# A change to a kernel

A Trainium2 kernel in raw Bass. Each change is traced through the code before it is run; then its result is given, and at the end why.

## The inputs

From the reference program:

~~~python
D_MODEL = 1024
BATCH = 1
SEQ = 512
DEPTH = 2
DEC_BATCH = 8
DEC_SEQ = 1
PAST_LEN = 512
PAGE_SIZE = 128
N_EVEN = (DEPTH + 1) // 2
N_ODD = DEPTH // 2
POOL_WIDTH = D_MODEL // 2
POOL_WINDOWS = (2, 4, 8, 16)
POOL_GROUP = POOL_WIDTH // len(POOL_WINDOWS)
POOL_BUF = max(POOL_WINDOWS) - 1
DIFF_HEADS = 4
DIFF_HALF = 64
DIFF_HEAD_DIM = 2 * DIFF_HALF
DIFF_WIDTH = DIFF_HEADS * DIFF_HEAD_DIM
Q_BLOCK = 128
EVEN_IN = POOL_WIDTH + 3 * DIFF_WIDTH
EVEN_MIX = POOL_WIDTH + DIFF_WIDTH
REL_BUCKETS = 32
REL_MAX_DIST = 128
GDN_HEADS = 8
GDN_DK = 128
GDN_DV = 128
GDN_CONV = 4
GDN_CHUNK = 64
GDN_QKV = GDN_HEADS * (2 * GDN_DK + GDN_DV)
ODD_IN = GDN_QKV + GDN_HEADS * GDN_DV + 2 * GDN_HEADS
D_FF = -(-8 * D_MODEL // (3 * 256)) * 256
EPS = 1e-6
kernel_name = 'hybrid_pool_diffattn_gdn_decode_step'
~~~

The reference program's inputs, by name, type and shape:

~~~text
x_prompt: float32 [1, 512, 1024]
x_sample: float32 [8, 1, 1024]
cache_k: float32 [40, 1, 128, 4, 128]
cache_v: float32 [40, 1, 128, 4, 128]
page_table: int32 [8, 4]
state_pool: float32 [1, 8, 15, 512]
state_conv: float32 [1, 8, 3, 3072]
state_delta: float32 [1, 8, 8, 128, 128]
norm_mix: float32 [2, 1024]
norm_ffn: float32 [2, 1024]
norm_final: float32 [1024]
rel_bias: float32 [32, 4]
w_in_even: float32 [1, 1024, 2048]
pool_w: float32 [1, 4, 128, 128]
pool_scale: float32 [1, 512]
lambda_q1: float32 [1, 64]
lambda_k1: float32 [1, 64]
lambda_q2: float32 [1, 64]
lambda_k2: float32 [1, 64]
subln_w: float32 [1, 128]
w_out_even: float32 [1, 1024, 1024]
w_in_odd: float32 [1, 1024, 4112]
conv_w: float32 [1, 4, 3072]
a_log: float32 [1, 8]
dt_bias: float32 [1, 8]
o_norm: float32 [1, 128]
w_out_odd: float32 [1, 1024, 1024]
w_gate_up: float32 [2, 1024, 5632]
w_down: float32 [2, 2816, 1024]
~~~

## The kernel

This version passes the check below. Parts that the changes do not touch are left out, as marked.

~~~python
import concourse.bass as bass
from concourse import mybir
from contextlib import ExitStack
D, SEQ, NDEC, PAST, PAGE = 1024, 512, 8, 512, 128
T = SEQ + NDEC
CH = T // 2
KD = D // 128
H0, HALF = 4, 64
PW = (2, 4, 8, 16)
DFF = 2816
KF = DFF // 128
HG = 8
OUT1_CALLS = (4, 5, 8, 10, 12, 15, 16)
NPG = PAST // PAGE
WS = 64.0
EPS = 1e-6
LAM0 = 0.2
NEG = -1e30
# ... lines 19 to 21 left out
UNIT = KF * 128
PHASES = (("in0", 8, 2, KD * 256), ("out0", 4, 2, KD * 256), ("gu0", 22, 2, KD * 256), ("dn0", 8, 1, UNIT),
          ("in1", 16, 2, KD * 256), ("out1", 4, 2, KD * 256), ("gu1", 22, 2, KD * 256), ("dn1", 8, 1, UNIT))
FIRST_UNIT, FIRST_TILE, WORDS = {}, {}, []
# ... lines 26 to 30 left out
UNITS = _u
# ... lines 32 to 40 left out
P_MIX, P_FFN, P_FIN, P_POOL, P_SUB, P_ONORM, P_N = 0, 16, 32, 40, 44, 45, 46
def hybrid_trunk(nc, xT, w_in0, w_out0, w_gu, w_dn, w_in1, w_out1, params, convw, wab, gates, cache_k, cache_v, pages,
# ... lines 43 to 46 left out
    MUL, ADD, SUB, MAX, MIN = ALU.mult, ALU.add, ALU.subtract, ALU.max, ALU.min
    ctx = ExitStack()
    with ctx:
        def sb(name, shape, dt=f32):
            return ctx.enter_context(nc.sbuf_tensor(name, shape, dt))
        def sem(name):
            return ctx.enter_context(nc.semaphore(name))
        hT = sb("hT", [128, KD, T])
# ... lines 55 to 59 left out
        rstd = sb("rstd", [128, T])
        sq = sb("sq", [128, 2, T])
        ssq = sb("ssq", [128, T])
        par = sb("par", [128, P_N])
        ident = sb("ident", [128, 128])
        ones = sb("ones", [128, 128])
        onesD = sb("onesD", [128, 128])
        onesH = sb("onesH", [128, 128])
        epsc = sb("epsc", [128, 3])
# ... lines 69 to 72 left out
        pm = [P[:, 2 * j:2 * j + 2, 0:CH] for j in range(2)]
        stat = P[:, 4:6, 0:CH]
# ... lines 75 to 149 left out
        gD, bD = (a2(64).rearrange("p (h b) -> p h b", h=HG) for _ in range(2))
# ... lines 151 to 165 left out
        fh = a1(KF * T, f16).rearrange("p (a t) -> p a t", t=T)
        fl = a1(KF * T, f16).rearrange("p (a t) -> p a t", t=T)
# ... lines 168 to 170 left out
        yf = arena[:, 2 * KF * T // 2:2 * KF * T // 2 + KD * T].rearrange("p (a t) -> p a t", t=T)
        scratch = nc.dram_tensor("bias_scratch", (4, 128 * SKEW), f32).ap()
        x_in, x2_in, c_in = sem("x_in"), sem("x2_in"), sem("c_in")
        kv_in = [sem(f"kv_in{i}") for i in range(NKV)]
        w_in = [sem(f"w_in{i}") for i in range(2)]
        consts = sem("consts")
        hi_ready, lo_ready = sem("hi_ready"), sem("lo_ready")
        mm_done, pm_free = sem("mm_done"), sem("pm_free")
        z_hi, z_lo, sq_ready, ssq_ready, stat_ready = (sem("z_hi"), sem("z_lo"),
                                                                sem("sq_ready"), sem("ssq_ready"), sem("stat_ready"))
# ... lines 181 to 187 stand in the diff
        vt_ps, vt_done = sem("vt_ps"), sem("vt_done")
        dq_ready, s_ready, s_read, nm_ready, exp_done, a_ready = (sem("dq_ready"), sem("s_ready"), sem("s_read"),
                                                                    sem("nm_ready"), sem("exp_done"), sem("a_ready"))
        at_ps, at_done, pv_done, o_evac = sem("at_ps"), sem("at_done"), sem("pv_done"), sem("o_evac")
        kv_used, dp_ready, comb_ready, ad_ps, ad_done = (sem("kv_used"), sem("dp_ready"),
                                                         sem("comb_ready"), sem("ad_ps"), sem("ad_done"))
        dec_o = sem("dec_o")
        d_ready, pool_ps, m_hi, m_lo = sem("d_ready"), sem("pool_ps"), sem("m_hi"), sem("m_lo")
        osq, ostat, oln, ors_ready, yn_ready = (sem("osq"), sem("ostat"), sem("oln"), sem("ors_ready"),
                                                sem("yn_ready"))
        dext = sem("dext")
        l1_in, l1_free, ab_split, ab_ps, ab_step, rows_ready, tok_ps, tok_done = (
            sem("l1_in"), sem("l1_free"), sem("ab_split"), sem("ab_ps"), sem("ab_step"), sem("rows_ready"),
            sem("tok_ps"), sem("tok_done"))
        conv_done, tail_done, convd_done, csilu = (sem("conv_done"), sem("tail_done"), sem("convd_done"),
                                                   sem("csilu"))
        nsq, nstat, nln, nrs, nq = sem("nsq"), sem("nstat"), sem("nln"), sem("nrs"), sem("nq")
        head_done = {e: sem(f"head_{e}") for e in HEAD_TILES}
        S = {n: head_done[e] for e, tiles in HEAD_TILES.items() for n in tiles}
# ... lines 207 to 211 left out
        st_in = [sem(f"st_in{i}") for i in range(2)]
        st_out = [sem(f"st_out{i}") for i in range(2)]
        dprep, kqs_ps, du, du_ps, krow_s, urow_s, um_s, outer_ps, sdec, snew, zsilu = (
            sem("dprep"), sem("kqs_ps"), sem("du"), sem("du_ps"), sem("krow_s"),
            sem("urow_s"), sem("um_s"), sem("outer_ps"), sem("sdec"), sem("snew"), sem("zsilu"))
        o1sq, o1stat, o1ln, o1rs, yo, yz, m1_hi, m1_lo = (sem("o1sq"), sem("o1stat"), sem("o1ln"), sem("o1rs"),
                                                          sem("yo"), sem("yz"), sem("m1_hi"), sem("m1_lo"))
# ... lines 219 to 221 left out
        def paired(ap):
            return ap.rearrange("p (c n) -> p c n", c=2)
        @block.sync
        def _(sp):
            def weights(src, u, j, index, words):
                if not isinstance(u, int) or u >= 2:
                    sp.wait_ge(hi_ready, u - 1)
                    sp.wait_ge(lo_ready, u - 1)
                sp.dma_start(stage[:, j, 0:words], src[index].rearrange("a p n -> (a p) n")
                             if not isinstance(index, int) else src[index]).then_inc(w_in[j], 16)
            def stream(src, name, skip=0, until=None):
                base = FIRST_UNIT[name]
                n, words = [(c, w) for a, c, _, w in PHASES if a == name][0]
                with sp.Fori(skip // 2, (until or n) // 2) as i:
                    for j in range(2):
                        weights(src, base + 2 * i + j, j, bass.ds(2 * i + j, 1), words)
            sp.dma_start(par[:, :], params).then_inc(x_in, 16)
            sp.dma_start(hT[:, 0:4, :], xT[:, 0:4, :]).then_inc(x_in, 16)
            weights(w_in0, 0, 0, 0, WORDS[0])
            sp.dma_start(hT[:, 4:8, :], xT[:, 4:8, :]).then_inc(x2_in, 16)
# ... lines 242 to 272 left out
            sp.wait_ge(pm_free, FIRST_TILE["out0"])
# ... lines 274 to 281 left out
            stream(w_gu[0], "gu0", until=8)
            sp.wait_ge(pm_free, FIRST_TILE["gu0"])
# ... lines 284 to 304 left out
                sp.dma_start(o_ds[h], dS[:, h % 2, :]).then_inc(st_out[h % 2], 16)
                if h + 2 < HG:
                    sp.wait_ge(st_out[h % 2], 16 * (h // 2 + 1))
                    sp.dma_start(dS[:, h % 2, :], delta_state[h + 2]).then_inc(st_in[h % 2], 16)
            sp.wait_ge(convd_done, 2 * HG)
            sp.dma_start(o_ct, tail).then_inc(outs, 16)
            sp.dma_start(o_cs, cext).then_inc(outs, 16)
            sp.wait_ge(*G("s", 4 * HG))
            sp.dma_start(o_dp, sall).then_inc(outs, 16)
# ... lines 314 to 324 stand in the diff
                sp.wait_ge(st_out[j], 16 * NDEC // 2)
        @block.gpsimd
        def _(pool):
            steps = [0]
            def link(ins):
                steps[0] += 1
                ins.then_inc(pool_step, 1)
                pool.wait_ge(pool_step, steps[0])
# ... lines 333 to 336 left out
            nc.gpsimd.memset(onesD[:, :], 1.0 / D)
            nc.gpsimd.memset(onesH[:, :], 1.0 / 128)
            nc.gpsimd.memset(epsc[:, 0:1], EPS * WS * WS)
            nc.gpsimd.memset(epsc[:, 1:2], EPS)
            nc.gpsimd.memset(epsc[:, 2:3], EPS * 128)
            nc.gpsimd.memset(upad[:, :, 0:16], 0.0)
            nc.gpsimd.memset(qk2, 0.0)
            pool.nop().then_inc(consts, 1)
            pool.wait_ge(c_in, 16 * 8)
            for h in range(H0):
                link(nc.gpsimd.tensor_copy(tabB[0:33, h, :], tab[0:33, h:h + 1].to_broadcast([33, 128])))
            for m in range(2):
# ... lines 349 to 356 stand in the diff
                            pool.wait_ge(stat_ready, b)
                        ins = nc.gpsimd.tensor_copy(ssq[:, :], sq[:, 0, :])
                    else:
                        ins = nc.gpsimd.tensor_tensor(ssq[:, :], ssq[:, :], sq[:, k % 2, :], ADD)
                    ins.then_inc(ssq_ready, 1)
                    pool.wait_ge(ssq_ready, KD * b + k + 1)
            sum_squares(0)
            pool.wait_ge(strip_out, 16)
# ... lines 365 to 367 left out
            pool.wait_ge(pm_free, 4)
            for g, w in enumerate(PW):
                src = upad[:, g, 0:16 + SEQ]
                for l in range(g + 1):
                    s, lo = 1 << l, (2 << l) - 1
                    dst = win[:, l % 2, :]
                    link(nc.gpsimd.tensor_tensor(dst[:, lo:], src[:, lo:], src[:, lo - s:16 + SEQ - s], ADD))
# ... lines 375 to 387 left out
            sum_squares(1)
            def ffn_up(layer):
                name = f"gu{layer}"
                def body(i):
                    t = FIRST_TILE[name] + 4 * i
                    f = 2 * (11 * layer + i)
                    for j in range(2):
                        pool.wait_ge(silu_done, f + j + 1)
                        pool.wait_ge(pm_free, t + 2 + j + 1)
                        nc.gpsimd.tensor_tensor(gu[:, j, :], gt[:, j, :], ut[:, j, :], MUL).then_inc(prod_done, 1)
                    for j in range(2):
                        pool.wait_ge(f_hi, f + j + 1)
                        nc.gpsimd.tensor_tensor(fl[:, bass.ds(2 * i + j, 1), :], gu[:, j:j + 1, :],
                                                fh[:, bass.ds(2 * i + j, 1), :], SUB).then_inc(f_lo, 1)
# ... lines 402 to 405 left out
            sum_squares(2)
            pool.wait_ge(pm_free, FIRST_TILE["in1"])
# ... lines 408 to 410 left out
            def tail_of(h, kind):
                pool.wait_ge(pm_free, FIRST_TILE["in1"] + 4 * h + kind + 1)
                nc.gpsimd.tensor_copy(tail[:, 8 * kind + h, :], pre[:, (3 * h + kind) % 2, SEQ:SEQ + 11]
                                      ).then_inc(tail_done, 1)
            def decode_conv(h, kinds):
# ... lines 416 to 420 left out
                for i in range(4):
                    wt = cw[:, i, a].unsqueeze(2).to_broadcast([128, n, NDEC])
                    link(nc.gpsimd.tensor_tensor(dst if i == 0 else ctmp[:, 0:n, :], cext[:, a, :, i], wt, MUL))
                    if i > 0:
                        link(nc.gpsimd.tensor_tensor(dst, dst, ctmp[:, 0:n, :], ADD))
                pool.nop().then_inc(convd_done, 1)
            def square(h, kind):
# ... lines 428 to 431 left out
                nc.gpsimd.tensor_tensor(sq[:, kind, :], x, x, MUL).then_inc(nsq, 1)
# ... lines 433 to 494 left out
                    select_head(p)
                    tail_of(p, 2)
                    square(p, 0)
                    square(p, 1)
                    decode_conv(p, (2,))
                    normalize(p, 0)
                    normalize(p, 1)
            gate_out(HG - 1)
# ... lines 503 to 513 stand in the diff
                act.wait_ge(w_in[j], 16)
                nc.scalar.activation(wh[:, j, 0:words], stage[:, j, 0:words], ACT.Copy, scale=WS).then_inc(hi_ready, 1)
            def next_split(name, i, j):
                base, per = FIRST_UNIT[name], [p for a, _, p, _ in PHASES if a == name][0]
                if isinstance(i, int) and base + 2 * i + j + 2 >= UNITS:
                    return
                words = WORDS[base + 2 * i + j + 2] if isinstance(i, int) else WORDS[base + j + 2]
                act.wait_ge(w_in[j], 16 * (base // 2 + i + 2))
                act.wait_ge(mm_done, FIRST_TILE[name] + per * (2 * i + j + 1))
                nc.scalar.activation(wh[:, j, 0:words], stage[:, j, 0:words], ACT.Copy, scale=WS).then_inc(hi_ready, 1)
            def square_tile(b, k):
                if KD * b + k >= 2:
                    act.wait_ge(ssq_ready, KD * b + k - 1)
                nc.scalar.activation(sq[:, k % 2, :], hT[:, k, :], ACT.Square).then_inc(sq_ready, 1)
            def norm_tile(b, k, name):
                act.wait_ge(pm_free, FIRST_TILE[name] + k + 1)
                if b < 4:
                    nc.scalar.activation(zh[:, k, :], hT[:, k, :], ACT.Copy,
                                         scale=par[:, NORM[b] + k:NORM[b] + k + 1]).then_inc(z_hi, 1)
                else:
                    nc.scalar.activation(yf[:, k, :], hT[:, k, :], ACT.Copy, scale=par[:, P_FIN + k:P_FIN + k + 1]
                                         ).then_inc(z_hi, 1)
                square_tile(b, k)
            def norm_factor(b):
                act.wait_ge(stat_ready, b + 1)
                c = epsc[:, 0:1] if b < 4 else epsc[:, 1:2]
                nc.scalar.activation(paired(rstd[:, :]), stat, ACT.Ln, scale=WS * WS if b < 4 else 1.0, bias=c
                                     ).then_inc(ln_done, 1)
                act.wait_ge(ln_done, b + 1)
                nc.scalar.activation(rstd[:, :], rstd[:, :], ACT.Exp, scale=-0.5).then_inc(rstd_ready, 1)
            act.preload_act_table_set("natural_log_exp_and_others")
            for half in range(2):
                act.wait_ge(*((x_in, 32) if half == 0 else (x2_in, 16)))
                for k in range(4 * half, 4 * half + 4):
                    nc.scalar.activation(zh[:, k, :], hT[:, k, :], ACT.Copy, scale=par[:, NORM[0] + k:NORM[0] + k + 1]
                                         ).then_inc(z_hi, 1)
                if half == 0:
# ... lines 551 to 558 left out
            next_split("in0", 0, 0)
            for h in range(H0):
                act.wait_ge(strip_ps, h + 1)
                nc.scalar.activation(strips[:, h, :].rearrange("p (c n) -> p c n", c=2),
                                     P[:, 6:8, 0:NB // 2] if h % 2 == 0 else P[:, 4:6, 0:NB // 2], ACT.Copy
                                     ).then_inc(strip_ready, 1)
            act.wait_ge(lam_ps, 1)
            nc.scalar.activation(lame, P[:, 6, 0:2], ACT.Exp).then_inc(act_step, 1)
            next_split("in0", 0, 1)
            for i in range(1, 4):
                for j in range(2):
                    if i + j < 4:
                        next_split("in0", i, j)
            for c in range(4):
                act.wait_ge(vt_ps, c + 1)
                nc.scalar.activation(vtok[:, c, :], P[:, 4 + c, :], ACT.Copy).then_inc(vt_done, 1)
            next_split("in0", 3, 1)
            for s in range(16):
# ... lines 577 to 579 left out
                for m in range(2):
                    nc.scalar.activation(pr[:, m, 0:w], pr[:, m, 0:w], ACT.Exp, bias=nm[:, m:m + 1],
# ... lines 582 to 585 left out
                nc.scalar.activation(aT[:, 0:w], P[:, 6, 0:w], ACT.Copy).then_inc(at_done, 1)
                if qt == 3:
                    act.wait_ge(pv_done, s + 1)
                    nc.scalar.activation(oT[:, h, 0:SEQ], P[:, 7, :], ACT.Copy).then_inc(o_evac, 1)
                if s == 8:
                    act.wait_ge(dp_ready, 1)
                    nc.scalar.activation(td[0:64, :], td[0:64, :], ACT.Exp, bias=tsm[0:64, 1:2],
                                         accum_out=tsm[0:64, 2:3]).then_inc(act_step, 1)
                if s == 10:
                    act.wait_ge(ad_ps, 1)
                    act.wait_ge(consts, 3)
                    nc.scalar.activation(aD, P[:, 0, 128:160], ACT.Copy)
                    for g in range(NPG):
                        v = apad[:, g * 256:(g + 1) * 256]
                        for h1 in range(H0):
                            ins = nc.scalar.activation(v[:, h1:h1 + 36 * 7 + 1:36], P[:, 0, g * 32 + h1:g * 32 + 32:4],
                                                       ACT.Copy)
                    ins.then_inc(ad_done, 1)
                if qt == 2:
                    g = h
                    act.wait_ge(pool_ps, g + 1)
                    nc.scalar.activation(paired(mh[:, g, :]), P[:, 2:4, 0:CH], ACT.Copy,
                                         scale=par[:, P_POOL + g:P_POOL + g + 1]).then_inc(m_hi, 1)
            act.wait_ge(kv_used, 2 * NDEC)
            nc.scalar.activation(td[0:32, 0:512], P[0:32, 1, :], ACT.Copy).then_inc(ad_done, 1)
            def mix_hi(h):
                act.wait_ge(yn_ready, h + 1)
                nc.scalar.activation(mh[:, 4 + h, :], yn[h % 2], ACT.Copy).then_inc(m_hi, 1)
            act.wait_ge(dec_o, 1)
            for h in range(H0):
                if h >= 2:
                    act.wait_ge(ostat, h - 1)
                nc.scalar.activation(sq[:, h % 2, :], oT[:, h, :], ACT.Square).then_inc(osq, 1)
            for h in range(H0):
# ... lines 620 to 622 left out
                nc.scalar.activation(paired(ors[h % 2]), P[:, 4 + 2 * (h % 2):6 + 2 * (h % 2), 0:CH], ACT.Ln,
                                     bias=epsc[:, 1:2]).then_inc(oln, 1)
                act.wait_ge(oln, h + 1)
                nc.scalar.activation(ors[h % 2], ors[h % 2], ACT.Exp, scale=-0.5).then_inc(ors_ready, 1)
# ... lines 627 to 629 left out
            def project_out(name, b):
                for i in range(2 if name[:3] == "out" else 4):
                    for j in range(2):
                        for k in ((4 * i + 2 * j, 4 * i + 2 * j + 1) if name[:3] == "out" else (2 * i + j,)):
                            norm_tile(b, k, name)
                        next_split(name, i, j)
                norm_factor(b)
            def ffn_up(layer):
                name = f"gu{layer}"
                act.preload_act_table(ACT.Silu)
                def body(i):
                    t = FIRST_TILE[name] + 4 * i
                    f = 2 * (11 * layer + i)
                    for j in range(2):
                        act.wait_ge(pm_free, t + j + 1)
# ... lines 645 to 655 left out
            project_out("out0", 1)
            ffn_up(0)
            project_out("dn0", 2)
            act.wait_ge(l1_in, 16 * 5)
            nc.scalar.activation(wabh.rearrange("p k n -> p (k n)"), wabf, ACT.Copy, scale=WS).then_inc(ab_split, 1)
            nc.scalar.activation(gate[0:8, 2:3], gate[0:8, 0:1], ACT.Exp).then_inc(ab_step, 1)
            act.wait_ge(ab_step, 2)
            nc.scalar.activation(rowt[32:40, 1, :], rowt[32:40, 0, :], ACT.Exp, scale=-1.0)
            nc.scalar.activation(rowt[0:8, 1, :], rowt[0:8, 1, :], ACT.Exp).then_inc(ab_step, 1)
            act.wait_ge(ab_step, 3)
            nc.scalar.activation(rowt[0:8, 1, :], rowt[0:8, 1, :], ACT.Ln, bias=ones[0:8, 0:1]).then_inc(ab_step, 1)
            def norm_l2(h, kind):
# ... lines 668 to 671 left out
                nc.scalar.activation(paired(rs2[:, kind, :]), stat, ACT.Ln, scale=128.0 if kind == 0 else 1.0,
                                     bias=epsc[:, 2:3] if kind == 0 else epsc[:, 1:2]).then_inc(nln, 1)
                act.wait_ge(nln, m + 1)
                nc.scalar.activation(rs2[:, kind, :], rs2[:, kind, :], ACT.Exp, scale=-0.5).then_inc(nrs, 1)
# ... lines 676 to 681 left out
            def silu_vz(h):
                act.wait_ge(pm_free, FIRST_TILE["in1"] + 4 * h + 4)
# ... lines 684 to 687 left out
            def head_square(h):
# ... lines 689 to 692 left out
                nc.scalar.activation(ssq[:, :], oh1[:, h % 2, :], ACT.Square).then_inc(o1sq, 1)
            def head_factor(h):
# ... lines 695 to 697 left out
                nc.scalar.activation(paired(ors1), stat, ACT.Ln, bias=epsc[:, 1:2]).then_inc(o1ln, 1)
                act.wait_ge(o1ln, h + 1)
                nc.scalar.activation(ors1, ors1, ACT.Exp, scale=-0.5).then_inc(o1rs, 1)
            def head_hi(h):
                act.wait_ge(yz, h + 1)
                nc.scalar.activation(mh1[:, h, :], yn1, ACT.Copy).then_inc(m1_hi, 1)
            next_split("in1", 0, 0)
# ... lines 705 to 710 left out
            nc.scalar.activation(tokm, P[:, 6, 0:160].rearrange("p (c n) -> p c n", c=4), ACT.Copy
                                 ).then_inc(tok_done, 1)
            def evac(dst, bank, ready, name, h):
                act.wait_ge(*G(ready, h + 1))
                nc.scalar.activation(dst, P[:, bank, :], ACT.Copy).then_inc(S[name], 1)
            for h in range(HG):
                p, n = h + 1, h - 1
                act.wait_ge(*G("gb_ps", h + 1))
                nc.scalar.activation(gamB, P[:, 2, :], ACT.Exp).then_inc(S["gam"], 1)
                nc.scalar.activation(gD[:, h, :], P[:, 7, 0:8], ACT.Exp).then_inc(S["gd"], 1)
# ... lines 721 to 723 left out
                nc.scalar.activation(et, et, ACT.Exp).then_inc(S["et"], 1)
                nc.scalar.activation(kd4, d4, ACT.Exp).then_inc(S["kd4"], 1)
                act.preload_act_table(ACT.Silu)
                next_split("in1", h, 1)
# ... lines 728 to 732 left out
                for c in range(4):
                    ins = nc.scalar.activation(Kd[:, c * 128:(c + 1) * 128], P[:, 7, c * 128:(c + 1) * 128], ACT.Copy,
                                               scale=kd4[:, c:c + 1])
# ... lines 736 to 741 left out
                for c in range(4):
                    ins = nc.scalar.activation(bV[:, c * 128:(c + 1) * 128], P[:, 5, c * 128:(c + 1) * 128], ACT.Copy,
                                               scale=tokm[:, c, 32 + h:33 + h])
# ... lines 745 to 748 left out
                for l in range(3):
                    act.wait_ge(*G("x_ps", 3 * h + l + 1))
                    nc.scalar.activation(dt2_x, P[:, 5, :], ACT.Copy).then_inc(S["x"], 1)
                    if l == 0:
# ... lines 753 to 755 left out
                        nc.scalar.activation(krow[0:8, :], P[0:8, 4, 32:160], ACT.Copy).then_inc(krow_s, 1)
                    if l == 1:
                        act.wait_ge(du_ps, h + 1)
                        nc.scalar.activation(urow[0:8, :], P[0:8, 4, 160:288], ACT.Copy).then_inc(urow_s, 1)
                if p < HG:
                    next_split("in1", p, 0)
# ... lines 762 to 766 left out
                    norm_l2(p, 0)
                act.wait_ge(*G("o_ps", h + 1))
                if h >= 2:
                    act.wait_ge(yo, h - 1)
                nc.scalar.activation(oh1[:, h % 2, 0:SEQ], P[:, 7, :], ACT.Copy).then_inc(S["o"], 1)
                if p < HG:
                    norm_l2(p, 1)
                head_square(h)
            head_factor(HG - 1)
# ... lines 776 to 782 stand in the diff
            def link(ins):
                steps[0] += 1
                ins.then_inc(dve_step, 1)
                dve.wait_ge(dve_step, steps[0])
            def split_lo(u, j, words):
                dve.wait_ge(hi_ready, u + 1)
                nc.vector.scalar_tensor_tensor(out=wl[:, j, 0:words], in0=stage[:, j, 0:words], scalar=WS,
                                               in1=wh[:, j, 0:words], op0=MUL, op1=SUB).then_inc(lo_ready, 1)
            def next_split(name, i, j):
                base = FIRST_UNIT[name]
                if isinstance(i, int) and base + 2 * i + j + 2 >= UNITS:
                    return
                words = WORDS[base + 2 * i + j + 2] if isinstance(i, int) else WORDS[base + j + 2]
                split_lo(base + 2 * i + j + 2, j, words)
            def norm_lo(b, k):
                dve.wait_ge(z_hi, KD * b + k + 1)
                nc.vector.scalar_tensor_tensor(out=zl[:, k, :], in0=hT[:, k, :],
                                               scalar=par[:, NORM[b] + k:NORM[b] + k + 1], in1=zh[:, k, :],
# ... lines 801 to 809 left out
            dve.wait_ge(rstd_ready, 1)
            for u in range(8):
                for j in range(2):
                    t = 2 * u + j
                    dve.wait_ge(mm_done, t + 1)
                    if t < 4:
                        nc.vector.tensor_tensor(paired(upad[:, t, 16:]), pm[j], paired(rstd[:, :]), MUL
                                                ).then_inc(pm_free, 1)
                    else:
                        nc.vector.scalar_tensor_tensor(out=paired(qkv[:, t - 4, :]), in0=pm[j],
                                                       scalar=HALF ** -0.5 if t < 8 else 1.0,
                                                       in1=paired(rstd[:, :]), op0=MUL, op1=MUL).then_inc(pm_free, 1)
                if u < 7:
                    next_split("in0", u // 2, u % 2)
                if u == 2:
                    dve.wait_ge(act_step, 1)
                    nc.vector.scalar_tensor_tensor(out=nlam, in0=lame[:, 1:2], scalar=-LAM0, in1=lame[:, 0:1],
                                                   op0=ADD, op1=SUB).then_inc(lam_ready, 1)
                if u == 1:
                    dve.wait_ge(pm_free, 4)
                    link(nc.vector.tensor_copy(ext[:, :, :, 15], upad[:, :, 16 + SEQ:]))
                    for g, w in enumerate(PW):
                        ins = nc.vector.tensor_reduce(out=extsum[:, g, :], in_=ext[:, g, :, 16 - w:], axis=AX.X, op=ADD)
                    link(ins)
                    dve.nop().then_inc(dext, 1)
                if u == 5:
                    dve.wait_ge(pm_free, 8)
                    dve.wait_ge(consts, 2)
                    for m in range(2):
                        part = slice(64 * m, 64 * m + 64)
                        for half in range(2):
                            for b in range(4):
                                at = 264 * b + 32 * half + m
                                nc.vector.tensor_copy(qpad[half][part, at:at + 66 * 3 + 1:66],
                                                      qkv[part, 0:4, SEQ + 4 * half + b])
            dve.wait_ge(x_in, 32)
            link(nc.vector.tensor_scalar(subw, par[:, P_SUB:P_SUB + 1], 1 - LAM0, None, MUL))
            dve.wait_ge(pm_free, 16)
# ... lines 848 to 854 left out
            next_split("in0", 3, 1)
            def decode_softmax(s):
# ... lines 857 to 862 left out
                elif s == 9:
                    link(nc.vector.scalar_tensor_tensor(out=tsm[0:64, 3:4], in0=sel[0:64, 1:2], scalar=nlam[0:64, :],
                                                        in1=sel[0:64, 0:1], op0=MUL, op1=ADD))
# ... lines 866 to 872 left out
            for s in range(16):
# ... lines 874 to 877 left out
                for m in range(2):
                    dve.wait_ge(s_ready, 2 * s + m + 1)
                    nc.vector.tensor_tensor_reduce(out=pr[:, m, 0:w], in0=P[:, 4 + m, 0:w], in1=biasT[:, h, 512 - w:],
                                                   scale=1.0, scalar=NEG, op0=ADD, op1=MAX,
# ... lines 882 to 889 left out
                nc.vector.scalar_tensor_tensor(out=am[:, 0:w], in0=pr[:, 0, 0:w], scalar=rl[:, 0:1],
                                               in1=pr[:, 1, 0:w], op0=MUL, op1=ADD).then_inc(a_ready, 1)
                decode_softmax(s)
                if qt == 3:
                    g = h
                    dve.wait_ge(m_hi, g + 1)
                    nc.vector.scalar_tensor_tensor(out=paired(ml[:, g, :]), in0=P[:, 2:4, 0:CH],
                                                   scalar=par[:, P_POOL + g:P_POOL + g + 1], in1=paired(mh[:, g, :]),
# ... lines 898 to 919 left out
            def project_out(name, b):
                pairs = name[:3] == "out"
                for i in range(2 if pairs else 4):
                    for j in range(2):
                        ks = (4 * i + 2 * j, 4 * i + 2 * j + 1) if pairs else (2 * i + j,)
                        for n, k in enumerate(ks):
                            slot = n if pairs else j
                            dve.wait_ge(mm_done, FIRST_TILE[name] + k + 1)
                            nc.vector.scalar_tensor_tensor(out=paired(hT[:, k, :]), in0=pm[slot], scalar=1 / WS,
                                                           in1=paired(hT[:, k, :]), op0=MUL, op1=ADD
                                                           ).then_inc(pm_free, 1)
                        if b < 4:
                            for k in ks:
                                norm_lo(b, k)
                        next_split(name, i, j)
            def ffn_up(layer, b):
                name = f"gu{layer}"
                dve.wait_ge(rstd_ready, b + 1)
                def body(i):
                    t = FIRST_TILE[name] + 4 * i
                    f = 2 * (11 * layer + i)
                    for part, dst in enumerate((gt, ut)):
                        for j in range(2):
                            dve.wait_ge(mm_done, t + 2 * part + j + 1)
                            if not isinstance(i, int) or i > 0:
                                dve.wait_ge(prod_done, f + j - 1)
                            nc.vector.tensor_tensor(paired(dst[:, j, :]), pm[j], paired(rstd[:, :]), MUL
                                                    ).then_inc(pm_free, 1)
# ... lines 948 to 955 left out
            def leave(h, kind):
                t = FIRST_TILE["in1"] + 4 * h + kind
                acc = pm[kind % 2] if h == 0 else pm[0]
                dve.wait_ge(mm_done, t + 1)
# ... lines 960 to 968 left out
                nc.vector.tensor_tensor(paired(dst), acc, paired(rstd[:, :]), MUL).then_inc(pm_free, 1)
# ... lines 970 to 974 left out
            dve.wait_ge(rstd_ready, 3)
# ... lines 976 to 981 left out
            def convolve(h, kind, i):
                a, e = 8 * kind + h, 3 * h + kind
                x, c = pre[:, e % 2, :], qkvc[:, h % 2, kind, 0:SEQ]
                if i == 0:
                    dve.wait_ge(pm_free, FIRST_TILE["in1"] + 4 * h + kind + 1)
# ... lines 987 to 1008 left out
            def split_quarter(u, j, c):
                q = slice(c * UQ, (c + 1) * UQ)
                dve.wait_ge(hi_ready, u + 1)
                ins = nc.vector.scalar_tensor_tensor(out=wl[:, j, q], in0=stage[:, j, q], scalar=WS,
                                                     in1=wh[:, j, q], op0=MUL, op1=SUB)
                if c == 3:
                    ins.then_inc(lo_ready, 1)
# ... lines 1016 to 1019 left out
            def add(dst, bank, src, ready, name, count, op=ADD):
                dve.wait_ge(*G(ready, count))
                if op == ADD:
                    nc.vector.tensor_tensor(dst, P[:, bank, :], src, ADD).then_inc(S[name], 1)
                else:
                    nc.vector.tensor_tensor(dst, src, P[:, bank, :], SUB).then_inc(S[name], 1)
            def head_scale(h):
# ... lines 1027 to 1029 left out
                nc.vector.scalar_tensor_tensor(out=yn1, in0=oh1[:, h % 2, :], scalar=par[:, P_ONORM:P_ONORM + 1],
                                               in1=ors1, op0=MUL, op1=MUL).then_inc(yo, 1)
            def decode_update(h):
# ... lines 1033 to 1042 left out
                nc.vector.tensor_tensor(oh1[:, h % 2, SEQ:], od, t8, ADD).then_inc(du, 1)
# ... lines 1044 to 1049 left out
            def decode_state(h):
# ... lines 1051 to 1053 left out
                nc.vector.tensor_tensor(v, P[:, 2:4, :], v, ADD).then_inc(snew, 1)
            dve.wait_ge(tok_done, 1)
            for h in range(HG):
# ... lines 1057 to 1084 left out
                nc.vector.scalar_tensor_tensor(out=four(ya), in0=four(ddt), scalar=-1.0,
                                               in1=ident[:, :].unsqueeze(1).to_broadcast([128, 4, 128]),
                                               op0=MUL, op1=ADD).then_inc(S["y1"], 1)
# ... lines 1088 to 1129 left out
                for c in range(4):
# ... lines 1131 to 1139 left out
                    else:
                        dve.wait_ge(*G("s", 4 * h + c))
                        nc.vector.scalar_tensor_tensor(out=dst, in0=sping[:, (c - 1) % 2, :],
                                                       scalar=gamB[:, c * 128 + 127:c * 128 + 128], in1=P[:, 3, cc],
                                                       op0=MUL, op1=ADD).then_inc(S["s"], 1)
                    if p < HG:
                        split_quarter(FIRST_UNIT["in1"] + 2 * p + 2, 0, c)
                if p < HG - 1:
                    leave(p, 3)
# ... lines 1149 to 1160 stand in the diff
                for k in range(nk) if ks is None else ks:
                    if ready is not None:
                        ready(k)
                    o = woff + k * stride
                    for w, x in ((wh, xh), (wh, xl), (wl, xh)):
                        for c in range(2):
                            mm = nc.tensor.matmul(pm[j][:, c, :], w[:, wslot, o:o + 128],
                                                  x[:, k, c * CH:(c + 1) * CH],
                                                  start=(k == 0 and w is wh and x is xh),
                                                  stop=(k == nk - 1 and w is wl))
                return mm
            def unit(name, i, j, xh, xl, ready=None, between=None):
                base, per, words = FIRST_UNIT[name], *[(p, w) for a, _, p, w in PHASES if a == name][0]
                pe.wait_ge(hi_ready, base + 2 * i + j + 1)
                pe.wait_ge(lo_ready, base + 2 * i + j + 1)
                nk = KF if per == 1 else KD
                for n in range(per):
                    slot = n if per == 2 else j
                    t = FIRST_TILE[name] + per * (2 * i + j) + n
                    if not isinstance(t, int) or t >= 2:
                        pe.wait_ge(pm_free, t - 1)
                    product(slot, j, 128 * n, xh, xl, nk, words // nk, ready=ready if n == 0 else None
# ... lines 1183 to 1190 stand in the diff
                with pe.Fori(max(first, 1), n) as i:
                    for j in range(2):
                        unit(name, i, j, xh, xl)
            def phase_in_two(name, xh, xl, early, done, mid, ready):
                base, t = FIRST_UNIT[name], FIRST_TILE[name]
                pe.wait_ge(hi_ready, base + 1)
                pe.wait_ge(lo_ready, base + 1)
                pe.wait_ge(pm_free, t - 1)
                if done < early:
                    product(0, 0, 0, xh, xl, KD, 256, range(done, early), ready)
                mid()
                pe.wait_ge(pm_free, t)
                product(1, 0, 128, xh, xl, KD, 256, range(early), ready)
                for n in range(2):
                    product(n, 0, 128 * n, xh, xl, KD, 256, range(early, KD), ready).then_inc(mm_done, 1)
                unit(name, 0, 1, xh, xl)
                phase(name, xh, xl, first=1)
# ... lines 1208 to 1211 left out
            def statistics(b):
                pe.wait_ge(ssq_ready, KD * (b + 1))
                if b > 0:
                    pe.wait_ge(rstd_ready, b)
                for c in range(2):
                    mm = nc.tensor.matmul(stat[:, c, :], onesD[:, :], ssq[:, c * CH:(c + 1) * CH], start=True, stop=True)
                mm.then_inc(stat_ready, 1)
            unit("in0", 0, 0, zh, zl, z_ready(0))
            pe.wait_ge(consts, 1)
            statistics(0)
            pe.wait_ge(tabB_ready, 1)
            pe.wait_ge(c_in, 16 * 8)
            for h in range(H0):
                if h == 1:
                    pe.wait_ge(rstd_ready, 1)
# ... lines 1227 to 1235 left out
            unit("in0", 0, 1, zh, zl)
            phase("in0", zh, zl, first=1)
            pe.wait_ge(pm_free, 16)
            pe.wait_ge(rstd_ready, 1)
# ... lines 1240 to 1293 left out
            for s in range(16):
# ... lines 1295 to 1304 left out
                if qt == 2:
# ... lines 1306 to 1308 left out
                    for c in range(2):
                        mm = nc.tensor.matmul(P[:, 2 + c, 0:CH], poolw[:, h, :], dT[:, c * CH:(c + 1) * CH],
# ... lines 1311 to 1344 left out
            def f_ready(layer):
                def wait(k):
                    pe.wait_ge(f_lo, KF * layer + k + 1)
                return wait
# ... lines 1349 to 1352 left out
            pe.wait_ge(rstd_ready, 3)
# ... lines 1354 to 1375 left out
            def project_part(h, part):
                kind, k = divmod(part, KD)
                u, n = 2 * h + kind // 2, kind % 2
                if k == 0:
                    pe.wait_ge(hi_ready, FIRST_UNIT["in1"] + u + 1)
                    pe.wait_ge(lo_ready, FIRST_UNIT["in1"] + u + 1)
                    pe.wait_ge(pm_free, FIRST_TILE["in1"] + 4 * h + kind)
# ... lines 1383 to 1387 left out
                if k == KD - 1:
                    mm.then_inc(mm_done, 1)
# ... lines 1390 to 1399 left out
            def ready(h, *names):
# ... lines 1401 to 1409 left out
            def output_part(k):
                if k == 0:
                    pe.wait_ge(hi_ready, FIRST_UNIT["out1"] + 1)
                    pe.wait_ge(lo_ready, FIRST_UNIT["out1"] + 1)
                    pe.wait_ge(pm_free, FIRST_TILE["out1"])
                pe.wait_ge(m1_lo, k + 1)
                product(0, 0, 0, mh1, ml1, KD, 256, (k,))
            pe.wait_ge(pm_free, FIRST_TILE["in1"] + 4)
            pe.wait_ge(tok_done, 1)
            for h in range(HG):
                q, k, v = (qkvc[:, h % 2, i, 0:SEQ] for i in range(3))
                done, calls = [0], [0]
                def fill(n):
                    first = 28 if h == HG - 1 else 0
                    last = 28 if h == HG - 2 else 32
                    for part in range(first + done[0], min(first + done[0] + n, last)):
# ... lines 1426 to 1431 left out
                ready(h, "selb")
                if h >= 1:
                    pe.wait_ge(*G("s", 4 * h))
                    ready(h - 1, "o")
# ... lines 1436 to 1448 left out
                ready(h, "kb")
                chunks(4, k, kbg_w, "kk_ps")
                ready(h, "gd", "bd")
                turn(7, k, "tk_ps")
                fill(3)
                ready(h, "nt")
                turn(6, nt_z, "n_ps")
                fill(2)
                ready(h, "kbg")
                turn(4, kbg_w, "tkb_ps")
                fill(1)
                ready(h, "d", "dt", "gam")
# ... lines 1461 to 1463 left out
                ready(h, "d2", "dt2", "nf", "kd")
                chunks(6, dt2_x, d2_8, "d4_ps")
                chunks(7, d2_8, dt2_x, "dt4_ps")
                ready(h, "y1")
                chunks(2, d2_8, ya, "y2_ps")
                ready(h, "at")
# ... lines 1470 to 1472 left out
                ready(h, "d4", "dt4", "y2", "kp")
# ... lines 1474 to 1476 left out
                ready(h, "d8", "y3")
# ... lines 1478 to 1486 left out
                ready(h, "bv")
# ... lines 1488 to 1514 left out
                for c in range(4):
                    cc = slice(c * 128, (c + 1) * 128)
                    s_prev = sping[:, (c - 1) % 2, :]
                    if c == 1:
                        ready(h, "w", "qd")
# ... lines 1520 to 1529 left out
                    nc.tensor.matmul(P[:, 3, cc], Kd[:, cc], ets_nf_u[:, cc], start=True, stop=True
                                     ).then_inc(S["ds_ps"], 1)
                    mm = nc.tensor.matmul(P[:, 7, cc], ets_nf_u[:, cc], At[:, cc], start=(c == 0), stop=True)
                    if c == 0:
                        fill(1)
                mm.then_inc(S["o_ps"], 1)
                fill(4)
            def out1_mid():
                pe.wait_ge(*G("s", 4 * HG))
# ... lines 1539 to 1546 stand in the diff
    import concourse.bacc as bacc
    from concourse.bass_utils import run_bass_kernel_spmd
    a = {k: np.asarray(v) for k, v in inputs.items()}
    f = np.float32
    def units(w, width):
        k, n = w.shape
        return np.ascontiguousarray(w.reshape(k // 128, 128, n // width, width).transpose(2, 1, 0, 3)
                                    ).reshape(n // width, 128, -1)
    def rows(v):
# ... lines 1556 to 1626 left out
~~~

## The check

Each version is built for the chip and then run in the instruction-level simulator with its race detector on. The run must end, and the outputs must be finite and agree with the reference within bounds. A version can fail by a data race, a semaphore race, a deadlock, NaN or inf, wrong values, a read of memory that it has not written, or a refusal by the build. The simulator fills memory that was never written with NaN and refuses most reads of bytes that still belong to an earlier tile. The race detector takes semaphore waits and drains, with what follows from them, as order. Queue order serves between TensorE's matmuls and transposes, except in the row-tile case below; on another engine it does not order a compute instruction's write after an earlier compute instruction's read, whatever the distance. It also counts as data races, when nothing orders them, two engines on one PSUM bank and 32-partition quadrant, reads included; two matmuls from different row tiles of one tiling mode into one bank and quadrant; and two Pool instructions in which different Q7 cores both read or both write the same 16 partitions, the cores being counted from each operand's start partition. A wait on an engine's compute instruction covers its earlier compute instructions. Most reads of SBUF or PSUM bytes last written under another tensor's name are refused, padding included.

## Change 1, to the kernel above

~~~diff
--- before.py
+++ after.py
@@ -181,7 +181,7 @@
         ln_done, rstd_ready = sem("ln_done"), sem("rstd_ready")
         silu_done, prod_done, f_hi, f_lo = sem("silu_done"), sem("prod_done"), sem("f_hi"), sem("f_lo")
         outs, dve_step, pool_step, act_step = sem("outs"), sem("dve_step"), sem("pool_step"), sem("act_step")
-        y_dve, y_pool = sem("y_dve"), sem("y_pool")
+        y_dve, h_half, sq_half, stat_half = sem("y_dve"), sem("h_half"), sem("sq_half"), sem("stat_half")
         tabB_ready, strip_ps, strip_ready, strip_out, bias_in = (sem("tabB_ready"), sem("strip_ps"),
                                                                  sem("strip_ready"), sem("strip_out"), sem("bias_in"))
         lam_pr, lam_ps, lam_ready = sem("lam_pr"), sem("lam_ps"), sem("lam_ready")
@@ -314,11 +314,8 @@
             stream(w_out1, "out1", skip=2)
             stream(w_gu[1], "gu1")
             stream(w_dn[1], "dn1")
-            for k in (0, 1, 3, 2, 4, 6, 5, 7):
-                if k % 3 == 2:
-                    sp.wait_ge(y_pool, k // 3 + 1)
-                else:
-                    sp.wait_ge(y_dve, 2 * (k // 3) + k % 3 + 1)
+            for k in range(KD):
+                sp.wait_ge(y_dve, KD + k + 1)
                 sp.dma_start(o_y[:, k, :], yf[:, k, :]).then_inc(outs, 16)
             sp.wait_ge(outs, 16 * (7 + KD))
             for j in range(2):
@@ -349,8 +346,8 @@
                 link(nc.gpsimd.tensor_copy(tab64[0:33, :].rearrange("p (b h m) -> p b h m", b=NDEC, m=2)[:, :, :, m],
                                            tab[0:33, :].unsqueeze(1).to_broadcast([33, NDEC, H0])))
             pool.nop().then_inc(tabB_ready, 1)
-            def sum_squares(b):
-                for k in range(KD):
+            def sum_squares(b, n=KD):
+                for k in range(n):
                     pool.wait_ge(sq_ready, KD * b + k + 1)
                     if k == 0:
                         if b > 0:
@@ -503,11 +500,7 @@
             gate_lo(HG - 1)
             sum_squares(3)
             ffn_up(1)
-            sum_squares(4)
-            pool.wait_ge(rstd_ready, 5)
-            pool.wait_ge(z_hi, 5 * KD)
-            for k in range(2, KD, 3):
-                nc.gpsimd.tensor_tensor(yf[:, k, :], yf[:, k, :], rstd[:, :], MUL).then_inc(y_pool, 1)
+            sum_squares(4, KD - 1)
         @block.scalar
         def _(act):
             def split_hi(u, j, words):
@@ -776,7 +769,25 @@
             head_hi(HG - 1)
             project_out("out1", 3)
             ffn_up(1)
-            project_out("dn1", 4)
+            name = "dn1"
+            for i in range(4):
+                for j in range(2):
+                    if 2 * i + j < KD - 1:
+                        norm_tile(4, 2 * i + j, name)
+                    next_split(name, i, j)
+            act.wait_ge(ssq_ready, 4 * KD - 2)
+            for c in range(2):
+                act.wait_ge(h_half, c + 1)
+                nc.scalar.activation(sq[:, 1, c * CH:(c + 1) * CH], hT[:, KD - 1, c * CH:(c + 1) * CH], ACT.Square
+                                     ).then_inc(sq_half, 1)
+            nc.scalar.activation(yf[:, KD - 1, :], hT[:, KD - 1, :], ACT.Copy, scale=par[:, P_FIN + KD - 1:P_FIN + KD]
+                                 ).then_inc(z_hi, 1)
+            for c in range(2):
+                half = rstd[:, c * CH:(c + 1) * CH]
+                act.wait_ge(stat_half, c + 1)
+                nc.scalar.activation(half, stat[:, c, :], ACT.Ln, bias=epsc[:, 1:2]).then_inc(ln_done, 1)
+                act.wait_ge(ln_done, 4 + c + 1)
+                nc.scalar.activation(half, half, ACT.Exp, scale=-0.5).then_inc(rstd_ready, 1)
         @block.vector
         def _(dve):
             steps = [0]
@@ -1149,12 +1160,28 @@
             head_scale(HG - 1)
             project_out("out1", 3)
             ffn_up(1, 3)
-            project_out("dn1", 4)
-            dve.wait_ge(rstd_ready, 5)
+            name = "dn1"
+            for i in range(4):
+                for j in range(2):
+                    k = 2 * i + j
+                    dve.wait_ge(mm_done, FIRST_TILE[name] + k + 1)
+                    if k < KD - 1:
+                        nc.vector.scalar_tensor_tensor(out=paired(hT[:, k, :]), in0=pm[j], scalar=1 / WS,
+                                                       in1=paired(hT[:, k, :]), op0=MUL, op1=ADD).then_inc(pm_free, 1)
+                    next_split(name, i, j)
+            for c in range(2):
+                half = hT[:, KD - 1, c * CH:(c + 1) * CH]
+                nc.vector.scalar_tensor_tensor(out=half, in0=pm[1][:, c, :], scalar=1 / WS, in1=half, op0=MUL, op1=ADD
+                                               ).then_inc(h_half, 1)
             dve.wait_ge(z_hi, 5 * KD)
-            for k in range(KD):
-                if k % 3 < 2:
-                    nc.vector.tensor_tensor(yf[:, k, :], yf[:, k, :], rstd[:, :], MUL).then_inc(y_dve, 1)
+            for c in range(2):
+                dve.wait_ge(rstd_ready, 4 + c + 1)
+                if c == 0:
+                    for k in range(KD):
+                        nc.vector.tensor_tensor(yf[:, k, 0:CH], yf[:, k, 0:CH], rstd[:, 0:CH], MUL).then_inc(y_dve, 1)
+                else:
+                    for k in range(KD):
+                        nc.vector.tensor_tensor(yf[:, k, CH:T], yf[:, k, CH:T], rstd[:, CH:T], MUL).then_inc(y_dve, 1)
         @block.tensor
         def _(pe):
             def product(j, wslot, woff, xh, xl, nk, stride, ks=None, ready=None):
@@ -1183,8 +1210,8 @@
                             ).then_inc(mm_done, 1)
                     if n == 0 and between is not None:
                         between()
-            def phase(name, xh, xl, ready=None, between=None, first=0):
-                n = [c for a, c, _, _ in PHASES if a == name][0] // 2
+            def phase(name, xh, xl, ready=None, between=None, first=0, until=None):
+                n = until or [c for a, c, _, _ in PHASES if a == name][0] // 2
                 if first == 0:
                     unit(name, 0, 0, xh, xl, ready, between)
                     unit(name, 0, 1, xh, xl)
@@ -1539,8 +1566,21 @@
                 stat_head(HG - 1)
             phase_in_two("out1", mh1, ml1, HG - 1, len(OUT1_CALLS), out1_mid, lambda k: pe.wait_ge(m1_lo, k + 1))
             phase("gu1", zh, zl, z_ready(3), lambda: statistics(3))
-            phase("dn1", fh, fl, f_ready(1))
-            statistics(4)
+            phase("dn1", fh, fl, f_ready(1), until=3)
+            unit("dn1", 3, 0, fh, fl)
+            pe.wait_ge(hi_ready, UNITS)
+            pe.wait_ge(lo_ready, UNITS)
+            pe.wait_ge(pm_free, FIRST_TILE["dn1"] + KD - 2)
+            product(1, 1, 0, fh, fl, KF, 128, range(18))
+            pe.wait_ge(ssq_ready, 5 * KD - 1 - KD)
+            pe.wait_ge(rstd_ready, 4)
+            for c in range(2):
+                nc.tensor.matmul(stat[:, c, :], onesD[:, :], ssq[:, c * CH:(c + 1) * CH], start=True, stop=False)
+            product(1, 1, 0, fh, fl, KF, 128, range(18, KF)).then_inc(mm_done, 1)
+            for c in range(2):
+                pe.wait_ge(sq_half, c + 1)
+                nc.tensor.matmul(stat[:, c, :], onesD[:, :], sq[:, 1, c * CH:(c + 1) * CH], start=False, stop=True
+                                 ).then_inc(stat_half, 1)
 NORM = (P_MIX, P_FFN, P_MIX + 8, P_FFN + 8)
 def kernel(**inputs):
     import numpy as np
~~~

### Trace

1. Hunks, in order.
- Semaphores: `y_pool` goes; `h_half`, `sq_half`, `stat_half` arrive.
- SP: the output loop waits `y_dve` at `KD + k + 1`, 9 to 16.
- Pool: `sum_squares(b, n=KD)`; the last call is `sum_squares(4, KD - 1)`; the Pool share of the final multiply goes, with its waits on `rstd_ready` 5 and `z_hi` 40.
- ACT: `project_out("dn1", 4)` is written out. Tile 7 is squared in two halves into `sq[:, 1]`, `yf[:, 7]` follows, then Ln and Exp per half of `rstd`.
- DVE: dn1 is written out. Tile 7 goes in halves with `h_half`; the final multiply goes in halves with `y_dve`.
- PE: `phase` gets `until`. The last dn1 unit is split at k = 18, with the statistics matmul on `ssq` between and the `sq` matmuls after, in banks 4 and 5.

2. Counts at the end. `sum_squares(0..3)` raise `ssq_ready` by 8 each, to 32. The call for b = 4 with n = 7 waits `sq_ready` 33 to 39 and raises `ssq_ready` from 33 to 39. `z_hi`: 32 from four norms, 7 from `norm_tile(4, 0..6)`, 1 from the explicit copy, so 40 meets `dve.wait_ge(z_hi, 5 * KD)`. `rstd_ready` and `ln_done` stand at 4 and go to 5 and 6, matching `4 + c + 1`. `y_dve` ends at 16, and SP's k = 0 needs 9, the first multiply of the second half, by when all first halves are done. These counts close.

3. Can PE's dn1 tail stall? `phase(..., until=3)` runs units (0,0) and (0,1), then `Fori(1, 3)`. `unit("dn1", 3, 0, fh, fl)` is tile 6. Then `hi_ready` and `lo_ready` at `UNITS`: ACT and DVE's `next_split` with i = 2, j = 1 makes the last unit, and i = 3 returns. `pm_free` at `FIRST_TILE["dn1"] + 6` means that tile 5, the previous user of `pm[1]`, has left; DVE increments for k < 7. Nothing printed waits for a `pm_free` of tile 7. No cycle appears.

4. Accumulation. `product(1, 1, 0, fh, fl, KF, 128, range(18))` opens `pm[1]`, banks 2 and 3, with start at k = 0; the second call covers 18 to 21 with start false and stop at k = 21. Between them the statistics matmuls start groups in banks 4 and 5. The Trainium skill's PSUM page says that a `first_mm` clears only its own 2 KiB bank, so the open sums in 2 and 3 survive. The later `sq` matmuls continue banks 4 and 5 with start false. The sum is tiles 0 to 6 from `ssq` plus tile 7 from `sq`, which is complete if `ssq` holds all seven tiles.

5. Does PE wait until `ssq` holds seven tiles? The line is `pe.wait_ge(ssq_ready, 5 * KD - 1 - KD)`: 40 - 1 - 8 = 31. The seventh addition for b = 4 brings 39. The value 31 was reached by k = 6 of `sum_squares(3)`, a norm earlier, and `statistics(3)` already waited for 32. So this wait orders PE after nothing of b = 4.

6. Is there another path from Pool's b = 4 additions to PE's read? PE's nearby waits are `hi_ready` and `lo_ready` at `UNITS`, `pm_free` at dn1 + 6 and `rstd_ready` 4. The last follows norm 3. For `pm_free`, DVE's evacuation of tile 5 waits on `mm_done`, and its printed work before that waits on splits, not on Pool's b = 4 sums. For `hi_ready`, ACT's split of the last unit comes at i = 2, j = 1, after `norm_tile(4, 5)`, whose `square_tile` waits `ssq_ready` at 32 + 5 - 1 = 36. That transitively covers Pool's k = 0 to 3. The additions for k = 4, 5 and 6 (`ssq_ready` 37, 38, 39) are not covered.

Those instructions write `ssq[:, :]`; PE's `nc.tensor.matmul(stat[:, c, :], onesD[:, :], ssq[...], start=True, stop=False)` reads the same bytes. The 18 k-steps before it are 108 matmuls, which may give Pool time in practice, but time is not order. This pair is unordered in SBUF.

7. Does the ACT side have a matching hole? `act.wait_ge(ssq_ready, 4 * KD - 2)` is 30, also long met. The write is `sq[:, 1, ...]`, whose last Pool reader is k = 5 of b = 4, finishing at 38. The preceding `square_tile(4, 6)` waited only for 37, which covers k = 4. The other wait, `h_half`, comes from DVE after `mm_done` of tile 7, and PE's path holds only the order of step 6, up to 36. So Pool's read of `sq[:, 1, :]` at k = 5 and ACT's overwrite are unordered too: a second data race.

8. Remaining accesses. ACT reads `hT[:, 7]` after `h_half`. The whole-tile `yf[:, 7]` copy follows `h_half` 2. ACT reads bank 4 after `stat_half` 1, when PE writes only bank 5, so no bank conflict. DVE reads `pm[1]` after the final `mm_done`. Each `rstd` half is rewritten after `h_half`, which covers DVE's earlier reads. ACT's Ln waits `ln_done` before the Exp. DVE reads each half after its `rstd_ready`. These close.

9. Is this a semaphore race instead? `ssq_ready` is raised only by Pool, in order, each step waiting on its own count; the waits are merely too low. Nothing else there is ambiguous. Operands are legal on the engines used.

10. Forecast: the first fault should be a data race reported by the detector, on `sq[:, 1]` (Pool's k = 5 read against ACT's square) or on `ssq` (Pool's last additions against PE's statistics read). Both follow from thresholds that are KD too low, 30 and 31 in place of counts near 38 and 39. Wrong values could follow only on an unlucky schedule; the missing order is there on every schedule.

Verdict before the run: it fails with a data race (chance of passing: 3 in 100).

### Result

The version failed with a data race.

~~~text
RaceCondition: Single-core race (core 0)
READ(ssq) without proper synchronization with prior op WRITE(ssq) which is Pool instruction #471, but this READ is only synchronized with Pool instructions through #468.
Prior Instruction I-2275 :  PL TensorTensor wait:S[sq_ready]>=39 out=[dt.float32@ssq_set:[[520, 128], [1, 520]]] in=[dt.float32@ssq_set:[[520, 128], [1, 520]], dt.float32@sq_set:[[1040, 128], [1, 520]]] op=AluOpType.add  update:S[ssq_ready]++1
Current Instruction I-12638 :  PE Matmult wait:S[rstd_ready]>=4 out=[dt.float32@P_set+2048:[[4096, 128], [1, 260]]] in=[dt.float32@ssq_set:[[520, 128], [1, 260]], dt.float32@onesD_set:[[128, 128], [1, 128]]] start_tensor_calc=True stop_tensor_calc=False tile_size=(128, 128) tile_position=(0, 0) 
~~~

## Trying a fix

Step 6 found this race: Pool #471 is its tile 6 addition, raising `ssq_ready` to 39; #468 is its count 36. PE's 31 must be 39. Step 7's twin, `4 * KD - 2`, must be 38 before ACT overwrites `sq[:, 1]`.

~~~diff
--- before.py
+++ after.py
@@ -776,5 +776,5 @@
                         norm_tile(4, 2 * i + j, name)
                     next_split(name, i, j)
-            act.wait_ge(ssq_ready, 4 * KD - 2)
+            act.wait_ge(ssq_ready, 5 * KD - 2)
             for c in range(2):
                 act.wait_ge(h_half, c + 1)
@@ -1573,5 +1573,5 @@
             pe.wait_ge(pm_free, FIRST_TILE["dn1"] + KD - 2)
             product(1, 1, 0, fh, fl, KF, 128, range(18))
-            pe.wait_ge(ssq_ready, 5 * KD - 1 - KD)
+            pe.wait_ge(ssq_ready, 5 * KD - 1)
             pe.wait_ge(rstd_ready, 4)
             for c in range(2):
~~~

PE's 39 covers all seven additions into `ssq`, and ACT's 38 covers Pool's k = 5 read of `sq[:, 1]`. Neither should deadlock: Pool needs `sq_ready` 39 from `norm_tile(4, 6)`, which rests on tile 6, issued by PE before its wait. Pool stops at 39, so both counts are reachable. The remaining risk is a fault in the new tail that the first race hid, or one in left-out lines; the printed accesses show none. Chance of passing: 93 in 100.

The patched version passed the check.

The pass confirms both thresholds together, on the simulator only, as the patched version was not run on a chip. Neither hunk was tested alone. The patch cures the fault and keeps the split tail. "all seven additions" is inexact: k = 0 is a `tensor_copy`, followed by six additions. ACT's "must be 38" is also too strong: PE's 39, then tile 7's `mm_done` and `h_half`, already order Pool's read before the overwrite.

## Why change 1 failed

The deciding rule, that accesses of two engines to the same bytes need a wait if at least one of them is a write, is the check's; the Trainium skill's architecture page agrees that engines are independent and that unsynced access is a real hazard. Before the change, `statistics(4)` waited for `KD * (b + 1)` = 40, all eight of Pool's steps. A chip could sum partial squares (not run).

The trace in hindsight. The forecast was right. Step 5 decided it, finding the guard far below the count needed, and step 6 followed the other waits and found the last three additions open; the message bears both out. Step 5's "seventh addition" is inexact in wording only: count 39 is Pool's seventh step for b = 4, and its sixth addition.

Step 7's second race, on `sq[:, 1]`, is not named by the run. Its arithmetic holds for the failing version, and the patched version closes it. Step 10 left open which pair comes first; the message settles it as `ssq`. The pass of the patched version supports the closures of steps 2, 3, 4 and 8 in the simulator.

To carry over. When a reduction is split so that its last term takes another path, recompute each cumulative semaphore threshold from the calls before it: here four rounds of `KD` plus the terms needed, and check both the reader of the sum and the writer that reuses a term's buffer.
